# SBUF layout of the split activations: a padded tile step for x and hidden, relocated tables and a smaller DMA scratch

A Trainium2 kernel in raw Bass, reviewed for correctness before it was run.

## The reference

~~~python
import math
import jax, jax.numpy as jnp
from jax import lax
import numpy as np
D_MODEL = 2048
BATCH = 1
SEQ = 256
DEPTH = 1
N_META = 16
D_FF = 5632
EPS = 1e-6
HG_HEADS = 12
HG_DK = 128
HG_DV = 128
HG_K = HG_HEADS * HG_DK
HG_WIDTH = HG_HEADS * HG_DV
HG_CHUNK = 64
S5_GROUP = 16
S5_GROUPS = 32
S5_WIDTH = S5_GROUP * S5_GROUPS
S5_STATE = 64
DT_MIN = 1e-3
DT_MAX = 1e-1
IN_COLS = 3 * HG_K + HG_WIDTH + S5_WIDTH + 2 * D_MODEL
kernel_name = "hybrid_hgrn2_s5_macaron_meta"
def _rms_norm(x, g):
    xf = x.astype(jnp.float32)
    y = xf * lax.rsqrt(jnp.mean(xf * xf, axis=-1, keepdims=True) + EPS)
    return (y * g.astype(jnp.float32)).astype(x.dtype)
def _swiglu(x, w_gate, w_up, w_down):
    return (jax.nn.silu(x @ w_gate) * (x @ w_up)) @ w_down
def _split_points():
    sizes = (HG_K, HG_K, HG_WIDTH, HG_WIDTH, S5_WIDTH, D_MODEL)
    return [int(v) for v in np.cumsum(sizes)]
def _hgrn2_chunkwise(q, logf, k, v):
    B, L, H, DK = q.shape
    DV = v.shape[-1]
    n = L // HG_CHUNK
    def to_chunks(a):
        return a.reshape(B, n, HG_CHUNK, H, a.shape[-1]).swapaxes(0, 1)
    causal = jnp.tril(jnp.ones((HG_CHUNK, HG_CHUNK), bool))[None, :, :, None, None]
    def step(S, inp):
        qi, gi, ki, vi = inp
        b = jnp.cumsum(gi, axis=1)
        b_last = b[:, -1]
        o_inter = jnp.einsum('bthk,bhkv->bthv', qi * jnp.exp(b), S)
        diff = b[:, :, None] - b[:, None, :]
        decay = jnp.exp(jnp.where(causal, diff, -jnp.inf))
        attn = jnp.einsum('bthk,bshk,btshk->btsh', qi, ki, decay)
        o_intra = jnp.einsum('btsh,bshv->bthv', attn, vi)
        k_dec = ki * jnp.exp(b_last[:, None] - b)
        S_new = jnp.exp(b_last)[..., None] * S + jnp.einsum('bchk,bchv->bhkv', k_dec, vi)
        return S_new, o_inter + o_intra
    S0 = jnp.zeros((B, H, DK, DV), jnp.float32)
    _, o = lax.scan(step, S0, tuple(map(to_chunks, (q, logf, k, v))))
    return o.swapaxes(0, 1).reshape(B, L, H, DV)
def _s5_scan(u, lam_re, lam_im, log_step, b_re, b_im, c_re, c_im, d_skip):
    f32 = jnp.float32
    lr, li = lam_re.astype(f32), lam_im.astype(f32)
    dt = jnp.exp(log_step.astype(f32))[:, None]
    mag = jnp.exp(lr * dt)
    abar_re, abar_im = mag * jnp.cos(li * dt), mag * jnp.sin(li * dt)
    num_re, num_im = abar_re - 1.0, abar_im
    den = lr * lr + li * li
    coef_re = (num_re * lr + num_im * li) / den
    coef_im = (num_im * lr - num_re * li) / den
    br, bi = b_re.astype(f32), b_im.astype(f32)
    bbar_re = coef_re[..., None] * br - coef_im[..., None] * bi
    bbar_im = coef_re[..., None] * bi + coef_im[..., None] * br
    bu_re = jnp.einsum('blgp,gnp->blgn', u, bbar_re)
    bu_im = jnp.einsum('blgp,gnp->blgn', u, bbar_im)
    a_re = jnp.broadcast_to(abar_re, bu_re.shape)
    a_im = jnp.broadcast_to(abar_im, bu_im.shape)
    def combine(e1, e2):
        ar1, ai1, br1, bi1 = e1
        ar2, ai2, br2, bi2 = e2
        return (ar2 * ar1 - ai2 * ai1,
                ar2 * ai1 + ai2 * ar1,
                ar2 * br1 - ai2 * bi1 + br2,
                ar2 * bi1 + ai2 * br1 + bi2)
    _, _, xr, xi = lax.associative_scan(combine, (a_re, a_im, bu_re, bu_im), axis=1)
    y = (jnp.einsum('gpn,blgn->blgp', c_re.astype(f32), xr)
         - jnp.einsum('gpn,blgn->blgp', c_im.astype(f32), xi))
    return y + d_skip.astype(f32) * u
def _mixer(u, lb, w_in, hg_norm, hg_w_proj, s5_lam_re, s5_lam_im, s5_log_step,
           s5_b_re, s5_b_im, s5_c_re, s5_c_im, s5_d, s5_w_glu_a, s5_w_glu_b, w_out):
    f32 = jnp.float32
    B, L, _ = u.shape
    proj = u @ w_in
    q, f_logit, i_in, g_out, s5_u, gate_hg, gate_s5 = jnp.split(proj, _split_points(), axis=-1)
    qh = (jax.nn.silu(q.astype(f32)) * HG_DK ** -0.5).reshape(B, L, HG_HEADS, HG_DK)
    f = lb + (1.0 - lb) * jax.nn.sigmoid(f_logit.astype(f32))
    logf = jnp.log(f).reshape(B, L, HG_HEADS, HG_DK)
    kh = (1.0 - f).reshape(B, L, HG_HEADS, HG_DK)
    vh = i_in.astype(f32).reshape(B, L, HG_HEADS, HG_DV)
    pad = HG_CHUNK - N_META
    padw = ((0, 0), (pad, 0), (0, 0), (0, 0))
    o = _hgrn2_chunkwise(jnp.pad(qh, padw), jnp.pad(logf, padw),
                         jnp.pad(kh, padw), jnp.pad(vh, padw))[:, pad:]
    o = o * lax.rsqrt(jnp.mean(o * o, axis=-1, keepdims=True) + EPS)
    o = o.reshape(B, L, HG_WIDTH) * hg_norm.astype(f32) * jax.nn.silu(g_out.astype(f32))
    y_hg = o.astype(u.dtype) @ hg_w_proj
    us = s5_u.astype(f32).reshape(B, L, S5_GROUPS, S5_GROUP)
    ys = _s5_scan(us, s5_lam_re, s5_lam_im, s5_log_step, s5_b_re, s5_b_im,
                  s5_c_re, s5_c_im, s5_d)
    z = jax.nn.gelu(ys.reshape(B, L, S5_WIDTH)).astype(u.dtype)
    y_s5 = (z @ s5_w_glu_a) * jax.nn.sigmoid(z @ s5_w_glu_b)
    merged = jax.nn.sigmoid(gate_hg) * y_hg + jax.nn.sigmoid(gate_s5) * y_s5
    return merged @ w_out
def setup_inputs(seed: int = 0) -> dict:
    key = jax.random.key(seed)
    ks = jax.random.split(key, 32)
    f32 = jnp.float32
    def nrm(k, shape, scale):
        return jax.random.normal(k, shape, f32) * scale
    def gain(k, shape):
        return 1.0 + 0.02 * jax.random.normal(k, shape, f32)
    Ld = DEPTH
    n_idx = jnp.arange(S5_STATE, dtype=f32)
    return {
        "x": nrm(ks[0], (BATCH, SEQ, D_MODEL), 1.0),
        "meta_tokens": nrm(ks[1], (N_META, D_MODEL), 1.0),
        "norm_ffn1": gain(ks[2], (Ld, D_MODEL)),
        "ffn1_w_gate": nrm(ks[3], (Ld, D_MODEL, D_FF), D_MODEL ** -0.5),
        "ffn1_w_up": nrm(ks[4], (Ld, D_MODEL, D_FF), D_MODEL ** -0.5),
        "ffn1_w_down": nrm(ks[5], (Ld, D_FF, D_MODEL), D_FF ** -0.5),
        "norm_mix": gain(ks[6], (Ld, D_MODEL)),
        "w_in": nrm(ks[7], (Ld, D_MODEL, IN_COLS), D_MODEL ** -0.5),
        "hg_lower_bounds": nrm(ks[8], (Ld + 1, HG_K), 0.1),
        "hg_norm": gain(ks[9], (Ld, HG_WIDTH)),
        "hg_w_proj": nrm(ks[10], (Ld, HG_WIDTH, D_MODEL), HG_WIDTH ** -0.5),
        "s5_lam_re": -0.5 + nrm(ks[11], (Ld, S5_GROUPS, S5_STATE), 0.01),
        "s5_lam_im": math.pi * n_idx + nrm(ks[12], (Ld, S5_GROUPS, S5_STATE), 0.01),
        "s5_log_step": jax.random.uniform(ks[13], (Ld, S5_GROUPS), f32,
                                          math.log(DT_MIN), math.log(DT_MAX)),
        "s5_b_re": nrm(ks[14], (Ld, S5_GROUPS, S5_STATE, S5_GROUP), (2 * S5_GROUP) ** -0.5),
        "s5_b_im": nrm(ks[15], (Ld, S5_GROUPS, S5_STATE, S5_GROUP), (2 * S5_GROUP) ** -0.5),
        "s5_c_re": nrm(ks[16], (Ld, S5_GROUPS, S5_GROUP, S5_STATE), (2 * S5_STATE) ** -0.5),
        "s5_c_im": nrm(ks[17], (Ld, S5_GROUPS, S5_GROUP, S5_STATE), (2 * S5_STATE) ** -0.5),
        "s5_d": nrm(ks[18], (Ld, S5_GROUPS, S5_GROUP), 1.0),
        "s5_w_glu_a": nrm(ks[19], (Ld, S5_WIDTH, D_MODEL), S5_WIDTH ** -0.5),
        "s5_w_glu_b": nrm(ks[20], (Ld, S5_WIDTH, D_MODEL), S5_WIDTH ** -0.5),
        "w_out": nrm(ks[21], (Ld, D_MODEL, D_MODEL), D_MODEL ** -0.5),
        "norm_ffn2": gain(ks[22], (Ld, D_MODEL)),
        "ffn2_w_gate": nrm(ks[23], (Ld, D_MODEL, D_FF), D_MODEL ** -0.5),
        "ffn2_w_up": nrm(ks[24], (Ld, D_MODEL, D_FF), D_MODEL ** -0.5),
        "ffn2_w_down": nrm(ks[25], (Ld, D_FF, D_MODEL), D_FF ** -0.5),
        "norm_final": gain(ks[26], (D_MODEL,)),
    }
def reference(x, meta_tokens, norm_ffn1, ffn1_w_gate, ffn1_w_up, ffn1_w_down, norm_mix,
              w_in, hg_lower_bounds, hg_norm, hg_w_proj, s5_lam_re, s5_lam_im, s5_log_step,
              s5_b_re, s5_b_im, s5_c_re, s5_c_im, s5_d, s5_w_glu_a, s5_w_glu_b, w_out,
              norm_ffn2, ffn2_w_gate, ffn2_w_up, ffn2_w_down, norm_final):
    B = x.shape[0]
    meta = jnp.broadcast_to(meta_tokens.astype(x.dtype)[None], (B, N_META, D_MODEL))
    h = jnp.concatenate([meta, x], axis=1)
    lbs = jnp.cumsum(jax.nn.softmax(hg_lower_bounds.astype(jnp.float32), axis=0), axis=0)
    for l in range(DEPTH):
        h = h + 0.5 * _swiglu(_rms_norm(h, norm_ffn1[l]), ffn1_w_gate[l], ffn1_w_up[l], ffn1_w_down[l])
        mix = _mixer(_rms_norm(h, norm_mix[l]), lbs[l], w_in[l], hg_norm[l], hg_w_proj[l],
                     s5_lam_re[l], s5_lam_im[l], s5_log_step[l], s5_b_re[l], s5_b_im[l],
                     s5_c_re[l], s5_c_im[l], s5_d[l], s5_w_glu_a[l], s5_w_glu_b[l], w_out[l])
        h = h + mix.astype(h.dtype)
        h = h + 0.5 * _swiglu(_rms_norm(h, norm_ffn2[l]), ffn2_w_gate[l], ffn2_w_up[l], ffn2_w_down[l])
    return _rms_norm(h, norm_final)[:, N_META:]
_drawn_inputs = setup_inputs
def setup_inputs(seed=0):
    import zlib
    import numpy as np
    out = dict(_drawn_inputs(seed))
    spreads = {}
    factors = {'meta_tokens': 2.78,
     'norm_ffn1': 6.141,
     'norm_mix': 5.666,
     'hg_lower_bounds': 8.0,
     'hg_norm': 21.989,
     's5_lam_re': 64.0,
     's5_lam_im': 40.184,
     's5_log_step': 41.8,
     's5_b_re': 56.968,
     's5_b_im': 56.792,
     's5_c_re': 56.224,
     's5_c_im': 55.656,
     'norm_ffn2': 23.826,
     'norm_final': 8.408}
    for name, (base, spread) in spreads.items():
        noise = np.random.default_rng([zlib.crc32(name.encode()), seed]).standard_normal(out[name].shape)
        drawn = base * np.exp(spread * noise) if base else spread * noise
        out[name] = __import__('jax').numpy.asarray(drawn.astype(out[name].dtype))
    for name, factor in factors.items():
        out[name] = (out[name] * factor).astype(out[name].dtype)
    return out
~~~

## The kernel before

This version passed the check below.

Parts that the change does not touch are left out, as marked.

~~~python
import concourse.bass as bass
from concourse import mybir
from contextlib import ExitStack
P = 128
D = 2048
DT = D // P
META, SEQ = 16, 256
T = META + SEQ
FF = 5632
HEADS, DK = 12, 128
HG = HEADS * DK
GROUPS, GP, STATE = 32, 16, 64
S5W = GROUPS * GP
UT = S5W // P
ST = GROUPS * STATE // P
SPU = ST // UT
EPS = 1e-6
LEVELS = 8
SLOTS = 6
KT, NC = 4, 256
RING = 4
LEAD = 3
FF_BLOCKS = FF // NC
HALVES = (12, 10)
HT = HALVES[0] * 2
HG_BLOCKS = HG // NC
U_BLOCK = 4 * HG_BLOCKS
GATE_BLOCK = U_BLOCK + S5W // NC
GATES = 2 * D // NC
GA = 6
GB = GATES - GA
PAIRED = HEADS - 1
FFN_QUADS = 2 * FF_BLOCKS + 2 * (FF // (KT * P))
Q_U = FFN_QUADS
Q_SCAN = Q_U + S5W // NC
Q_REST = Q_SCAN + ST
Q_HEADS = Q_REST + 3 * HG_BLOCKS - ST
Q_GLU = Q_HEADS + HG_BLOCKS + GATES
Q_PROJ = Q_GLU + 4 * (S5W // (KT * P))
Q_OUT = Q_PROJ + 2 * (HG // (KT * P))
Q_FFN2 = Q_OUT + 2 * (D // (KT * P))
UNITS = 4 * (Q_FFN2 + FFN_QUADS)
PASS_GLU, PASS_PROJ, PASS_OUT, PASS_FFN2 = 4, 8, 10, 12
PASSES_BEFORE = (0, PASS_GLU, PASS_FFN2, 16)
NORM_BANK = (7, 7, 7)
M_HEADS = 20
M_GLU = M_HEADS + HG_BLOCKS + GATES
GLU_BANK = (0, 4, 0, 4) + 3 * (2, 6, 0, 4)
GLU_FREE = {v: 4 * PASS_GLU + (v - 2 if v < 4 else v - 4) + 1 for v in (2, 3, *range(6, 16))}
PROJ_FREE = tuple(4 * PASS_GLU + 12 + GLU_BANK[12:].index(2 * j) + 1 for j in range(4))
PI = 3.14159265358979
TWO_PI_PARTS = (6.28125, 0.0019340515136718750, 1.2556659146e-06)
INV_TWO_PI = 0.15915494309189535
ROUNDER = 12582912.0
GELU_A, GELU_B = 0.044715, 1.5957691216057308
class Tally:
    def __init__(self, engine, sem):
        self.engine, self.sem, self.base, self.n = engine, sem, 0, 0
    def __call__(self, ins):
        ins.then_inc(self.sem, 1)
        self.n += 1
    def join(self):
        self.engine.wait_ge(self.sem, self.base + self.n)
    def turn(self, i, per):
        self.start, self.per = self.n + (self.base if isinstance(self.base, int) else 0), per
        self.base, self.n = i * per + self.start, 0
    def done(self, times):
        assert self.n == self.per, (self.n, self.per)
        self.base, self.n = self.start + times * self.per, 0
def program(nc, hT, gains, ffn1, w_in, hg_lb, hg_norm, w_proj, s5v, s5b, s5c, s5d, w_glu, w_out, ffn2, outT):
    f32, f32r, i32 = mybir.dt.float32, mybir.dt.float32r, mybir.dt.int32
    bf16 = mybir.dt.bfloat16
    ALU, ACT, AX = mybir.AluOpType, mybir.ActivationFunctionType, mybir.AxisListType
    MUL, ADD, SUB = ALU.mult, ALU.add, ALU.subtract
    ds = bass.ds
    top = ExitStack()
    with top:
        def sem(name):
            return top.enter_context(nc.semaphore(name))
        def sb(name, shape, dt=f32):
            return top.enter_context(nc.sbuf_tensor(name, shape, dt))
        raw = sb("raw", [P, RING, KT, NC])
        w_hi = sb("w_hi", [P, RING, KT, NC], f32r)
        w_lo = sb("w_lo", [P, RING, KT, NC], f32r)
        h = sb("h", [P, DT, T])
        x_home = sb("x_home", [P, DT * 2 * T], f32r)
        xs = x_home[:, :].rearrange("p (k s t) -> p k s t", k=DT, s=2)
        xq = x_home[:, 8:8 + DT * 2 * SEQ].rearrange("p (k s t) -> p k s t", k=DT, s=2)
        gain = sb("gain", [P, 4, DT])
        ones = sb("ones", [P, P])
        ident = sb("ident", [P, P])
        scr = sb("scr", [P, 6, T])
        lb = sb("lb", [P, 2, HEADS])
        hgn = sb("hgn", [P, HEADS])
        dsk = sb("dsk", [P, UT])
        mag = sb("mag", [P, ST])
        ss = sb("ss", [P, 2, 2])
        small = sb("small", [P, 4])
        spare = sb("spare", [P, 1])
        ps = top.enter_context(nc.psum_tensor("ps", [P, 8, 512], f32))
        def at(offset, name, shape, dt=f32):
            with ExitStack() as c:
                if offset:
                    c.enter_context(nc.sbuf_tensor("below_" + name, [P, offset], f32))
                return c.enter_context(nc.sbuf_tensor(name, shape, dt))
        TAB = 2 * HT * T + 2016
        hs = at(0, "hs", [P, HT, 2, T], f32r)
        hq = at(0, "hq", [P, HT, 2, SEQ], f32r)
        def x_side(index, side):
            return xq[:, :, side, :] if index == 2 else xs[:, :, side, :]
        def h_side(f, side):
            return hq[:, :, side, :] if f else hs[:, :, side, :]
        sv = at(2 * HT * T, "sv", [P, 14, ST])
        lbt = at(2 * HT * T + 1760, "lbt", [P, 3, HEADS])
        bd = at(2 * HT * T + 224, "bd", [P, 2, ST, 2 * GP])
        btmp = at(2 * HT * T + 1248, "btmp", [P, ST * 32])
        bprod = at(2 * HT * T + 1760, "bprod", [P, ST, GP])
        e_re = at(TAB, "e_re", [P, ST, T])
        e_im = at(TAB + ST * T, "e_im", [P, ST, T])
        bt = at(TAB + 2 * ST * T, "bt", [P, UT, 2, P])
        cd = at(TAB + 2 * ST * T + 1024, "cd", [P, ST, 2, 2 * GP])
        QFV = 3 * HEADS * T
        qfv = at(0, "qfv", [P, 3 * HEADS, T])
        ys = at(QFV, "ys", [P, UT, SEQ])
        U5 = QFV + UT * SEQ
        u5 = at(U5, "u5", [P, UT, T])
        st_u = at(8 * T, "st_u", [P, 2, SEQ], f32r)
        st_b = at(10 * T, "st_b", [P, 2, 2, P], f32r)
        past_meta = at(U5 + UT * T, "past_meta", [P, 2, ST, META])
        st_c = at(U5 + UT * T + T + 256, "st_c", [P, SPU, 2, 2 * GP])
        sx = at(U5 + UT * T + T + 512, "sx", [P, SPU, 2, SEQ])
        inv = at(U5 + UT * T + T + 512 + SPU * 2 * SEQ, "inv", [P, T])
        assert U5 + UT * T + 2 * T + 512 + SPU * 2 * SEQ <= TAB
        gates_a = at(QFV, "gates_a", [P, 2 * GA, SEQ])
        zs = at(QFV + 3072, "zs", [P, UT, 2, SEQ], f32r)
        z_hi, z_lo = zs[:, :, 0, :], zs[:, :, 1, :]
        gout = at(QFV + 5120, "gout", [P, HEADS, SEQ])
        HD = QFV + 5120 + 3072
        qs = at(HD, "qs", [P, LEVELS + 1, SEQ])
        ks = at(HD + 2304, "ks", [P, LEVELS, T])
        fm = at(HD + 2304 + 2176, "fm", [P, 544])
        v_four = at(HD + 5024, "v_four", [P, P])
        mask = at(HD + 6560, "mask", [P, SLOTS, P], bf16)
        dmask = at(HD + 5408, "dmask", [P, SLOTS, 32], bf16)
        prod = at(HD + 5536, "prod", [P, 2, SLOTS, 32])
        dia = at(HD + 5920, "dia", [P, 2, 32])
        sgs = at(HD + 6048, "sgs", [P, 2, SEQ])
        zg = at(U5, "zg", [P, UT, SEQ])
        att = at(HD + 6560, "att", [P, 3, P])
        att_m = at(HD + 6944, "att_m", [P, 2, P])
        v_tok = at(HD + 7200, "v_tok", [P, 2, P])
        v_meta = at(HD + 7456, "v_meta", [P, P])
        inv_seq = at(HD + 7584, "inv_seq", [P, SEQ])
        assert HD + 7584 + SEQ <= TAB + 2 * ST * T + 2048
        o_hi = at(0, "o_hi", [P, HEADS, T], f32r)
        o_lo = at(QFV + 5120, "o_lo", [P, HEADS, SEQ], f32r)
        gates_b = qfv[:, HEADS:3 * HEADS, 0:SEQ].rearrange("p (s b) t -> p s b t", s=2)
        y_a = at(HD, "y_a", [P, 8, SEQ])
        y_b = at(HD + 2048, "y_b", [P, 8, SEQ])
        ybuf = (y_a, y_b)
        y_tok = at(HD, "y_tok", [P, 2, D])
        last_four = at(HD + 2 * D, "last_four", [P, 4, SEQ])
# ... lines 163 to 258 left out
        def _(sp):
# ... lines 260 to 270 left out
            def passes(w, first_group, groups, q):
                for p in range(2):
# ... lines 273 to 275 left out
                    q += groups
                return q
            def load_x(k0, k1, landed):
                sp.dma_start(h[:, k0:k1, :], hT[:, k0:k1, :]).then_inc(landed, 16)
# ... lines 280 to 290 left out
            def load_small(j):
                if j == 0:
                    sp.dma_start(sv[:, 0:3, :], s5v).then_inc(small_in[1], 16)
                    sp.dma_start(lb[:, :, :], hg_lb).then_inc(small_in[2], 16)
                elif j == 1:
                    sp.dma_start(hgn[:, :], hg_norm).then_inc(small_in[3], 16)
                    sp.dma_start(dsk[:, :], s5d).then_inc(small_in[4], 16)
                elif j == 2:
                    sp.dma_start(btmp[:, 0:2 * ST * GP].rearrange("p (r j c) -> p r j c", r=2, j=ST), s5b)\
                        .then_inc(small_in[5], 16)
                else:
                    sp.wait_ge(consts, 2)
                    for g in range(2):
                        sp.dma_start(cd[64 * g:64 * g + 64, :, :, g * GP:(g + 1) * GP], s5c[64 * g:64 * g + 64])\
                            .then_inc(small_in[6 + g], 16)
            def ffn(w_gate, w_up, w_down, q):
# ... lines 307 to 343 left out
        def _(pe):
# ... lines 345 to 347 left out
            def keep_warm(n, bank):
                for _ in range(n):
                    pe.matmul(ps[:, bank, 0:P], ones[:, :], ones[:, :], start=True, stop=True)
            def unit(j, u, banks, n, rhs, start, stop, need=None, wide=False, by_tile=False):
                first = isinstance(u, int) and u < RING
                if not first:
# ... lines 354 to 356 left out
                for c, k in by_column if need is None else by_row:
# ... lines 358 to 370 left out
                    if wide:
                        pe.matmul(ps[:, banks + c, 0:2 * n].rearrange("p (s t) -> p s t", s=2), hi, x,
                                  start=start and k == 0, stop=False)
                    else:
                        pe.matmul(out, hi, xh, start=start and k == 0, stop=False)
                        pe.matmul(out, hi, xl, start=False, stop=False)
                    last = pe.matmul(out, lo, xh, start=False, stop=stop and k == KT - 1)
                    if by_tile and c == 0 and k == KT - 1:
                        last.then_inc(tile_done, 1)
                last.then_inc(unit_done, 1)
            def halves_of(x):
                return x[:, 0, :], x[:, 1, :], x
            def rows(parts, first, c0, n):
                return lambda k: halves_of(parts[:, first + k, :, c0:c0 + n])
            def column_block(q, banks, c0, x_need, between=None, fresh=False, wide=False, parts=xs):
                skipped = 0 if parts is xq else c0
                for j in range(4):
                    by_tile = fresh
# ... lines 389 to 392 left out
                    if between:
                        between(j)
            def one_pass(index, q, groups, parts, c0, n, need, free=None, wide=False, final=False):
                def quad(g, start, stop):
                    need(g)
                    for j in range(4):
# ... lines 399 to 402 left out
                        def rhs(k):
                            if parts is None:
                                kk = ds(g * 4 + k, 1)
                                return (o_hi[:, kk, 0:n].rearrange("p a t -> p (a t)"),
                                        o_lo[:, kk, :].rearrange("p a t -> p (a t)"), None)
                            if isinstance(g, int):
                                return halves_of(parts[:, 4 * g + k, :, c0:c0 + n])
                            return halves_of(parts[:, ds(g * 4 + k, 1), :, c0:c0 + n].rearrange("p a s t -> p (a s) t"))
                        unit(j, (g + q) * 4 + j, 2 * j, n, rhs, start, stop,
                             wide=wide and not (final and j == 3), by_tile=final and stop and j == 3)
                quad(0, True, groups == 1)
                if groups > 2:
                    with pe.Fori(1, groups - 1) as g:
                        quad(g, False, False)
                if groups > 1:
                    quad(groups - 1, False, True)
            def norm(index, c0):
                if index:
# ... lines 421 to 424 left out
            def last_norm():
                def sums(k, start, stop):
                    for b in range(2):
                        ins = pe.matmul(ps[:, 2 + b, 511:512], scr[:, k, META + b * P:META + (b + 1) * P], ones[:, 0:1],
                                        start=start, stop=stop)
                    return ins
                pe.wait_ge(pair_out, 4 * PASSES_BEFORE[3] - 2)
                pe.wait_ge(tile_sq, 1)
                sums(2, True, False)
                pe.wait_ge(folded, 4)
                sums(4, False, False)
                pe.wait_ge(sq_ready, 8 * 3 + 8)
                sums(3, False, True).then_inc(sq_used, 1)
                for q4 in range(4):
                    if q4 < 3:
# ... lines 440 to 450 left out
            def ffn(f, c0, q):
                first, index = 0, f * PASS_FFN2
                for blocks in HALVES:
# ... lines 454 to 456 left out
                    def first_blocks():
                        pe.wait_ge(gated, 1)
                        pe.wait_ge(hidden, 1)
                        for u in range(2 * RING):
                            g, s = u // 2, u % 2
                            unit(u % RING, u, 2 * s, T, rows(xs, 4 * g, 0, T), g == 0, g == 3, 4 * g)
                        column_block(2, 4, 0, 0, lambda j: norm(0, 0) if j == 0 else None)
                        pe.wait_ge(hidden, 2)
                        column_block(3, 2, 0, 0)
                    def block(b, mean=False):
                        pe.wait_ge(gated, b + done + 1)
                        column_block(b * 2 + q, 0, c0, f * 2 * DT, fresh=mean, wide=f == 1, parts=(xs, xq)[f])
                        if mean:
                            norm(2 * f, c0)
                        pe.wait_ge(hidden, b + done + 1)
                        column_block(b * 2 + q + 1, 2, c0, f * 2 * DT, wide=f == 1, parts=(xs, xq)[f])
                    peeled = 0 if first else 1
                    if peeled:
# ... lines 475 to 478 left out
                    for p in range(2):
                        def free(j):
                            if j < 2:
                                pe.wait_ge((gated, hidden)[j], 1 + done + blocks)
                        one_pass(index, q, blocks // 2, (hs, hq)[f], 0, T - c0,
                                 lambda g: pe.wait_ge(h_ready, g * 2 + done + 2), None if p else free, f == 1,
                                 bool(f and first and p))
# ... lines 486 to 495 left out
            for ut in range(UT):
                for r in range(2):
                    last = pe.transpose(ps[:, 4 + r, ut * P:(ut + 1) * P],
                                        bd[:, r, SPU * ut:SPU * (ut + 1), :].rearrange("p a b -> p (a b)"), ident[:, :])
            last.then_inc(bt_psum, 1)
            column_block(Q_U + 1, 2, 0, DT)
# ... lines 502 to 556 left out
            def score(hd):
# ... lines 558 to 566 left out
                for l in (0, 2, 3, 4, 5):
                    for b in range(2):
                        for g in range(0, P, 32):
                            keys = ks[:, max(l - 1, 0), META + b * P + g:META + b * P + g + 32]
                            both = 2 if l == 0 else 1
                            pe.matmul(ps[g:g + 32, 6, (b * SLOTS + l) * 32:(b * SLOTS + l + both) * 32]
                                      .rearrange("p (l t) -> p l t", l=both), keys,
                                      qs[:, l:l + both, b * P + g:b * P + g + 32], start=True, stop=True)
                pe.wait_ge(ot_done, hd + 1)
                for b in range(2):
# ... lines 577 to 582 left out
            def mix(hd):
                pe.wait_ge(att_ready, hd + 1)
                pe.wait_ge(v_ready, hd + 1)
                pe.matmul(ps[:, 2, 0:P], att[:, 0, :], v_tok[:, 0, :], start=True, stop=False)
                pe.matmul(ps[:, 2, 0:P], att_m[:, 0, :], v_meta[:, :], start=False, stop=True)
                pe.matmul(ps[:, 2, P:2 * P], att[:, 1, :], v_tok[:, 1, :], start=True, stop=False)
                pe.matmul(ps[:, 2, P:2 * P], att[:, 2, :], v_tok[:, 0, :], start=False, stop=False)
                pe.matmul(ps[:, 2, P:2 * P], att_m[:, 1, :], v_meta[:, :], start=False, stop=True).then_inc(o_done, 1)
            def back(hd):
                pe.wait_ge(on_ready, hd + 1)
# ... lines 593 to 605 left out
            with pe.Fori(0, PAIRED) as hd:
                head(hd)
            last = HEADS - 1
            score(last)
            pe.wait_ge(z_ready, 1)
# ... lines 611 to 618 left out
            glu(4)
            pe.wait_ge(ot_done, HEADS + 1)
            for v in range(5, 16):
                glu(v)
            for p in range(2):
                one_pass(PASS_PROJ + p, Q_PROJ + 3 * p, 3, None, 0, SEQ, lambda g: pe.wait_ge(o_ready, HEADS))
            for p in range(2):
                one_pass(PASS_OUT + p, Q_OUT + 4 * p, 4, xq, 0, SEQ, lambda g: pe.wait_ge(m_ready, g * 2 + 2),
                         wide=not p)
            ffn(1, META, Q_FFN2)
            last_norm()
        @block.scalar
        def _(act):
# ... lines 632 to 634 left out
            def split(q, j):
                slot = (j + LEAD) % 4
                if isinstance(q, int) and 4 * q + j + LEAD >= UNITS:
                    return
                q1 = q + (j + LEAD) // 4
                act.wait_ge(raw_ready[slot], q1 * 16 + 16)
# ... lines 641 to 684 left out
            def ffn(f, c0, q, between=None):
                first = 0
                for blocks in HALVES:
                    done = f * FF_BLOCKS + first
                    def block(b, mean=False, ahead=0):
                        start = mean and not f
                        if not start:
# ... lines 692 to 718 left out
                    for p in range(2):
                        def after(j, p=p):
# ... lines 721 to 723 left out
                            if f and k == 7:
                                last_square(1)
                                return
                            square(1 + 2 * f, c0, k)
                            if f and k == 6:
# ... lines 729 to 741 left out
            def head_inputs(hd):
                def tile(t):
                    return qfv[:, ds(hd + t, 1), :].rearrange("p a t -> p (a t)")
                act.activation(scr[:, 1, :], tile(HEADS), ACT.Sigmoid).then_inc(f_sig, 1)
                act.activation(scr[:, 0, 0:SEQ], tile(0)[:, META:T], ACT.Sigmoid)
                act.wait_ge(f_sig, hd + 1)
# ... lines 748 to 750 left out
                act.activation(v_four[:, :].rearrange("p (g t) -> p g t", g=4),
                               tile(2 * HEADS)[:, 0:32].unsqueeze(1).broadcast_to([P, 4, 32]), ACT.Copy).then_inc(v_staged, 1)
                act.wait_ge(f_made, hd + 1)
                act.activation(ks[:, 0, :], fm[:, 0:T], ACT.Identity, scale=-1.0, bias=small[:, 3:4]).then_inc(head_in, 1)
            def parameters(stage):
                if stage == 0:
                    act.wait_ge(small_in[1], 16)
                    act.activation(sv[:, 3, :], sv[:, 2, :], ACT.Exp).then_inc(sv_act, 1)
                    act.wait_ge(dve_step, 4)
                    act.activation(lbt[:, 0:2, :], lbt[:, 0:2, :], ACT.Exp).then_inc(lb_exp, 1)
                elif stage == 1:
                    act.wait_ge(sv_pool, 1)
                    act.activation(mag[:, :], sv[:, 4, :], ACT.Exp).then_inc(sv_act, 1)
                else:
                    act.wait_ge(sv_pool, 2)
                    act.activation(sv[:, 10:12, :], sv[:, 8:10, :], ACT.Sin).then_inc(sv_act, 1)
            act.wait_ge(consts, 1)
            act.activation(spare[:, :], small[:, 0:1], ACT.Copy)
# ... lines 769 to 981 left out
        def _(dve):
# ... lines 983 to 1028 left out
            def ffn(f, c0, q, between=None):
# ... lines 1030 to 1032 left out
                for blocks in HALVES:
                    done = f * FF_BLOCKS + first
                    def block(b, mean=False, ahead=0):
                        start = mean and not f
                        at_gate = 4 if not f and not mean and ahead else 0
# ... lines 1038 to 1084 left out
                    for p in range(2):
# ... lines 1086 to 1090 left out
                        def residual(j, p=p):
                            if f and first and p and j == 3:
                                residual_tile(1)
                                return
                            rows = slice(8 * p + 2 * j, 8 * p + 2 * j + 2)
                            if f:
# ... lines 1097 to 1118 left out
            def parameters(stage):
                if stage == 0:
                    dve.wait_ge(small_in[2], 16)
                    step(tt(lbt[:, 2, :], lb[:, 0, :], lb[:, 1, :], ALU.max))
                    step.join()
                    step(tt(lbt[:, 0, :], lb[:, 0, :], lbt[:, 2, :], SUB))
                    step(tt(lbt[:, 1, :], lb[:, 1, :], lbt[:, 2, :], SUB))
                if stage == 1:
                    dve.wait_ge(lb_exp, 1)
                    step(tt(lbt[:, 2, :], lbt[:, 0, :], lbt[:, 1, :], ADD))
                    step.join()
                    step(dve.reciprocal(lbt[:, 1, :], lbt[:, 2, :]))
                    step.join()
                    step(tt(lb[:, 0, :], lbt[:, 0, :], lbt[:, 1, :], MUL))
                    step.join()
                    step(ts(lb[:, 1, :], lb[:, 0, :], -1.0, 1.0, MUL, ADD))
                if stage == 2:
                    dve.wait_ge(sv_pool, 3)
                    dve.reciprocal(sv[:, 13, :], sv[:, 12, :]).then_inc(den_inv, 1)
            def first_lower(k):
                if k < KT - 1:
# ... lines 1140 to 1212 left out
            def take_scan_block(ut, jj):
                if jj:
                    take_block(ut * SPU + 2 + jj, qfv[:, ds(ut * 6 + HEADS + 2 * jj - 2, 2), :], 2 * (jj % 2), inv[:, :])
                else:
                    take_wide(ut * SPU + 2, qfv[:, ds(ut * 2, 2), META:T], 0, inv[:, META:T])
# ... lines 1218 to 1222 left out
            def scan_meta():
# ... lines 1224 to 1226 left out
                def tile(k):
                    return scr[:, k, 0:ST * META]
                def tiles(x):
                    return x.rearrange("p (u j) t -> p u j t", u=UT)
                out = [tile(k).rearrange("p (u j t) -> p u j t", u=UT, j=SPU) for k in range(4)]
                t_re, t_im = tiles(e_re[:, :, 0:META]), tiles(e_im[:, :, 0:META])
                step(tt(out[0], bm[:, :, 0], t_re, MUL))
                step(tt(out[1], bm[:, :, 0], t_im, MUL))
# ... lines 1235 to 1245 left out
            def scan_tiles(ut, before):
                if before is not None:
                    lower_inputs(ut)
                for jj in range(SPU):
                    tile = ut * SPU + jj
                    def e(table, c0):
                        return table[:, ds(ut * SPU + jj, 1), c0:T].rearrange("p a t -> p (a t)")
                    def both(table):
                        return table[:, ds(ut * SPU + jj, 1), META:T].broadcast_to([P, 2, SEQ])
                    if jj or before is not None:
                        split(tile + Q_SCAN, 0)
# ... lines 1257 to 1262 left out
                    bu = ps[:, 4 + jj, :].rearrange("p (r t) -> p r t", r=2)
                    step(tt(scr[:, 0:4:2, META:T], bu, both(e_re), MUL))
                    tt(scr[:, 1:4:2, META:T], bu, both(e_im), MUL).then_inc(bu_taken, 1)
                    split(tile + Q_SCAN, 1)
                    dve.wait_ge(bu_taken, tile + 2)
# ... lines 1268 to 1300 left out
            def level(i):
# ... lines 1302 to 1310 left out
                def wide(f, nb):
                    return f.unsqueeze(2).broadcast_to([P, nb, m])
                step.join()
                step(tt(k_new[:, :, 0, :], k_old[:, :, 0, :], wide(f_k[:, :, 1], n // m // 2), MUL))
# ... lines 1315 to 1370 left out
            def gate_o(hd, gates_made):
                dve.wait_ge(og_ready, gates_made)
                dve.wait_ge(ot_psum, hd + 1)
                stt(scr[:, 5, 0:SEQ], ps[:, 7, 0:SEQ], hgn[:, ds(hd, 1)],
                    gout[:, ds(hd, 1), :].rearrange("p a t -> p (a t)"), MUL, MUL).then_inc(ot_done, 1)
            def lower_o(hd):
# ... lines 1377 to 1425 left out
            with dve.Fori(HG_BLOCKS // 2, (HG_BLOCKS + GA) // 2) as hd:
                step.turn(hd - HG_BLOCKS // 2, 41)
                head(hd, [gates_a[:, ds(hd * 4 + 2 * c - 2 * HG_BLOCKS, 2), :] for c in range(2)], False)
            step.done(GA // 2)
            with dve.Fori((HG_BLOCKS + GA) // 2, PAIRED) as hd:
                step.turn(hd - (HG_BLOCKS + GA) // 2, 41)
                head(hd, [gates_b[:, :, ds(hd * 2 + c - HG_BLOCKS - GA, 1), :].rearrange("p s b t -> p s (b t)")
                                  for c in range(2)], False)
            step.done(PAIRED - (HG_BLOCKS + GA) // 2)
            def glu_split(v):
                split(Q_GLU + v // 4, v % 4)
            def glu_take(v):
                p, j = v // 8, v // 2 % 4
                yy, out = ybuf[p][:, 2 * j:2 * j + 2, :], ps[:, GLU_BANK[v]:GLU_BANK[v] + 2, 0:SEQ]
                if v % 2 == 0:
                    dve.wait_ge(unit_done, 4 * Q_GLU + RING + v + 1)
                    dve.tensor_copy(yy, out).then_inc(pair_out, 1)
                    return
                dve.wait_ge(glu_sig, v // 2 + 1)
                dve.wait_ge(pair_out, 4 * PASS_GLU + v)
                tt(yy, out, yy, MUL).then_inc(pair_out, 1)
                dve.wait_ge(pair_out, 4 * PASS_GLU + v + 1)
                step(tt(yy, yy, gates_b[:, :, (DT + 8 * p + 2 * j) // 2 - GA, :], MUL))
            last = HEADS - 1
            dve.wait_ge(scored, last + 1)
            masked()
# ... lines 1452 to 1467 left out
            for p in range(2):
                def take_proj(j, p=p):
# ... lines 1470 to 1476 left out
                    dve.wait_ge(mhi_ready, 4 * p + j + 1)
                    tt(xq[:, t:t + 2, 1, :], yy, xq[:, t:t + 2, 0, :].bitcast(f32), SUB).then_inc(m_ready, 1)
                plain_pass(Q_PROJ + 3 * p, 3, take_proj)
            for p in range(2):
# ... lines 1481 to 1514 left out
        def _(pool):
# ... lines 1516 to 1526 left out
            pool.memset(cd[:, :, :, :], 0.0).then_inc(consts, 1)
            pool.memset(bd[:, :, :, :], 0.0)
            v = [sv[:, i, :] for i in range(14)]
            lr, li = v[0], v[1]
            pool.wait_ge(sv_act, 1)
# ... lines 1532 to 1572 left out
            pool.wait_ge(small_in[5], 16)
            b = btmp[:, 0:2 * ST * GP].rearrange("p (r j c) -> p r j c", r=2, j=ST)
            for g in range(2):
                rows = slice(64 * g, 64 * g + 64)
                def coef(x):
                    return x[rows, :].unsqueeze(2).broadcast_to([64, ST, GP])
                for r, (other, op) in enumerate(((1, SUB), (0, ADD))):
                    out = bd[rows, r, :, g * GP:(g + 1) * GP]
                    chain(tt(out, b[rows, r, :, :], coef(c_re), MUL))
                    chain(tt(bprod[rows, :, :], b[rows, other, :, :], coef(c_im), MUL))
                    chain(tt(out, out, bprod[rows, :, :], op))
            pool.sem_inc(bbar_ready, 1)
            for g in range(2):
# ... lines 1586 to 1589 left out
            p_re, p_im, n_re, n_im = c, s, v[9], v[10]
            tmp = btmp[:, :].rearrange("p (j t) -> p j t", j=ST)
            n = 1
            while n < T:
                for t0 in range(0, min(n, T - n), 32):
                    w = min(32, n - t0, T - n - t0)
                    src, dst = slice(t0, t0 + w), slice(n + t0, n + t0 + w)
                    def power(x):
                        return x.unsqueeze(2).broadcast_to([P, ST, w])
                    for out, one, two, op in ((e_re, p_re, p_im, SUB), (e_im, p_im, p_re, ADD)):
                        chain(tt(out[:, :, dst], e_re[:, :, src], power(one), MUL))
# ... lines 1601 to 1619 left out
                ins = pool.tensor_copy(blocks[rows, :, jj, :], u5[rows, :, 0:META])
            ins.then_inc(meta_staged, 1)
            for t in range(UT - 1):
                pool.wait_ge(ys_done, t + 2)
                chain(tt(zg[:, t, :], ys[:, t, :], ys[:, t, :], MUL))
                chain(ts(zg[:, t, :], zg[:, t, :], GELU_A, 1.0, MUL, ADD))
                tt(zg[:, t, :], zg[:, t, :], ys[:, t, :], MUL).then_inc(z_arg, 1)
                pool.wait_ge(z_sig, t + 1)
                tt(ys[:, t, :], ys[:, t, :], zg[:, t, :], MUL).then_inc(z_val, 1)
            pool.wait_ge(ys_done, UT + 1)
            chain(pool.memset(mask[:, :, :], 0.0))
            chain(pool.affine_select(out=mask[:, 0, :], in_=mask[:, 0, :], compare_op=ALU.not_equal, fill=1.0, base=0,
                                     pattern=[[-1, P]], channel_multiplier=1))
            for l in range(1, SLOTS - 1):
                m = 1 << (l - 1)
                right = mask[:, l, :].rearrange("p (b s m) -> p b s m", s=2, m=m)[:, :, 1, :]
                nb = P // (2 * m)
                chain(pool.memset(right, 1.0))
                chain(pool.affine_select(out=right, in_=right, compare_op=ALU.is_ge, fill=0.0, base=0,
                                         pattern=[[-2 * m, nb], [0, m]], channel_multiplier=1))
                chain(pool.affine_select(out=right, in_=right, compare_op=ALU.is_ge, fill=0.0, base=m - 1,
                                         pattern=[[2 * m, nb], [0, m]], channel_multiplier=-1))
            m = 1 << (SLOTS - 2)
            late = mask[:, SLOTS - 1, :].rearrange("p (b m) -> p b m", m=m)
            chain(pool.memset(late, 1.0))
            chain(pool.affine_select(out=late, in_=late, compare_op=ALU.is_ge, fill=0.0, base=-1,
                                     pattern=[[m, P // m], [0, m]], channel_multiplier=-1))
            for g in range(0, P, 32):
                chain(pool.tensor_copy(dmask[g:g + 32, :, :], mask[g:g + 32, :, g:g + 32]))
            chain(pool.memset(att_m[:, :, :], 0.0))
            chain(pool.memset(v_meta[:, :], 0.0))
            pool.sem_inc(mask_ready, 1)
            with pool.Fori(0, HEADS) as hd:
                step.turn(hd, 2)
                pool.wait_ge(ss_ready, hd + 1)
                chain(tt(ss[:, 1, :], ss[:, 0, :], small[:, 0:1].broadcast_to([P, 2]), MUL))
                chain(tt(ss[:, 1, :], ss[:, 1, :], small[:, 1:2].broadcast_to([P, 2]), ADD))
                tt(ss[:, 1, :], ss[:, 1, :], small[:, 2:3].broadcast_to([P, 2]), ALU.pow).then_inc(rr_ready, 1)
            step.done(HEADS)
def kernel(x, meta_tokens, norm_ffn1, ffn1_w_gate, ffn1_w_up, ffn1_w_down, norm_mix, w_in, hg_lower_bounds, hg_norm,
           hg_w_proj, s5_lam_re, s5_lam_im, s5_log_step, s5_b_re, s5_b_im, s5_c_re, s5_c_im, s5_d, s5_w_glu_a,
           s5_w_glu_b, w_out, norm_ffn2, ffn2_w_gate, ffn2_w_up, ffn2_w_down, norm_final):
    import numpy as np
    import concourse.bacc as bacc
    from concourse.bass_utils import run_bass_kernel_spmd
    nc = bacc.Bacc("TRN2", target_bir_lowering=False, num_devices=1)
    arrays = {}
    def tensor(name, a):
        a = np.ascontiguousarray(a)
        arrays[name] = a
        return nc.dram_tensor(name, a.shape, mybir.dt.from_np(a.dtype), kind="ExternalInput").ap()
    def tiles(a, n):
        return np.asarray(a).reshape(n, P).T
    def rows(a):
        a = np.asarray(a)
        return a.reshape(-1, P, a.shape[1]).transpose(1, 0, 2)
    def units(name, w):
        w = np.asarray(w)
        across = w.shape[1] // NC
        packed = w.reshape(-1, KT, P, across, NC).transpose(0, 3, 2, 1, 4).reshape(-1, P, KT * NC)
        return tensor(name, packed), across
    args = [
        tensor("hT", rows(np.concatenate([np.asarray(meta_tokens), np.asarray(x)[0]]).T)),
        tensor("gains", np.stack([tiles(g, DT) for g in (norm_ffn1, norm_mix, norm_ffn2, norm_final)], 1)),
        [units(n, np.asarray(w)[0]) for n, w in (("gate1", ffn1_w_gate), ("up1", ffn1_w_up), ("down1", ffn1_w_down))],
        units("w_in", np.asarray(w_in)[0]),
        tensor("hg_lb", np.stack([tiles(r, HEADS) for r in np.asarray(hg_lower_bounds)], 1)),
        tensor("hg_norm", tiles(hg_norm, HEADS)),
        units("w_proj", np.asarray(hg_w_proj)[0]),
        tensor("s5v", np.stack([tiles(v, ST) for v in (s5_lam_re, s5_lam_im, np.repeat(np.asarray(s5_log_step)[0], STATE))], 1)),
        tensor("s5b", np.stack([np.asarray(b).reshape(ST, P, GP).transpose(1, 0, 2) for b in (s5_b_re, s5_b_im)], 1)),
        tensor("s5c", np.stack([np.asarray(c)[0].transpose(0, 2, 1).reshape(ST, P, GP).transpose(1, 0, 2)
                                for c in (s5_c_re, s5_c_im)], 2)),
        tensor("s5d", tiles(s5_d, UT)),
        [units(n, np.asarray(w)[0]) for n, w in (("glu_a", s5_w_glu_a), ("glu_b", s5_w_glu_b))],
        units("w_out", np.asarray(w_out)[0]),
        [units(n, np.asarray(w)[0]) for n, w in (("gate2", ffn2_w_gate), ("up2", ffn2_w_up), ("down2", ffn2_w_down))],
        nc.dram_tensor("outT", (SEQ, D), mybir.dt.float32, kind="ExternalOutput").ap(),
    ]
    program(nc, *args)
    r = run_bass_kernel_spmd(nc, [arrays], core_ids=[0])
    return r.results[0]["outT"][None]
~~~

## The change

The change gives every high/low pair of x and FFN1 hidden tiles a step of 576 floats, a whole number of 256-byte units, so that all tiles start at the same address residue. Small offsets (`HS = 24`, `xq` at 0, `hgn` placed before `w_lo`) set the residues of weights, x and hidden relative to each other. The S5 parameter and table regions move up behind the larger hidden buffer. The DMA scratch drops to 8 KiB to pay for the extra space.

~~~diff
--- before.py
+++ after.py
@@ -5,8 +5,10 @@
 D = 2048
 DT = D // P
 META, SEQ = 16, 256
 T = META + SEQ
+STEP, LOW = 576, 272
+DMA_SCRATCH = 8192
 FF = 5632
 HEADS, DK = 12, 128
 HG = HEADS * DK
 GROUPS, GP, STATE = 32, 16, 64
@@ -80,19 +82,22 @@
         def sb(name, shape, dt=f32):
             return top.enter_context(nc.sbuf_tensor(name, shape, dt))
         raw = sb("raw", [P, RING, KT, NC])
         w_hi = sb("w_hi", [P, RING, KT, NC], f32r)
+        hgn = sb("hgn", [P, HEADS])
         w_lo = sb("w_lo", [P, RING, KT, NC], f32r)
         h = sb("h", [P, DT, T])
-        x_home = sb("x_home", [P, DT * 2 * T], f32r)
-        xs = x_home[:, :].rearrange("p (k s t) -> p k s t", k=DT, s=2)
-        xq = x_home[:, 8:8 + DT * 2 * SEQ].rearrange("p (k s t) -> p k s t", k=DT, s=2)
+        def pairs(home, tiles):
+            both = home.rearrange("p (k x) -> p k x", k=tiles)[:, :, 0:2 * LOW]
+            return both.rearrange("p k (s t) -> p k s t", s=2)
+        x_home = sb("x_home", [P, DT * STEP], f32r)
+        xs = pairs(x_home[:, 0:DT * STEP], DT)
+        xq = x_home[:, 0:0 + DT * 2 * SEQ].rearrange("p (k s t) -> p k s t", k=DT, s=2)
         gain = sb("gain", [P, 4, DT])
         ones = sb("ones", [P, P])
         ident = sb("ident", [P, P])
         scr = sb("scr", [P, 6, T])
         lb = sb("lb", [P, 2, HEADS])
-        hgn = sb("hgn", [P, HEADS])
         dsk = sb("dsk", [P, UT])
         mag = sb("mag", [P, ST])
         ss = sb("ss", [P, 2, 2])
         small = sb("small", [P, 4])
@@ -102,20 +107,22 @@
             with ExitStack() as c:
                 if offset:
                     c.enter_context(nc.sbuf_tensor("below_" + name, [P, offset], f32))
                 return c.enter_context(nc.sbuf_tensor(name, shape, dt))
-        TAB = 2 * HT * T + 2016
-        hs = at(0, "hs", [P, HT, 2, T], f32r)
-        hq = at(0, "hq", [P, HT, 2, SEQ], f32r)
+        HID = HT * STEP
+        HS = 24
+        TAB = HID + HS + 2016
+        hs = pairs(at(HS, "hs", [P, HT * STEP], f32r)[:, :], HT)
+        hq = at(24, "hq", [P, HT, 2, SEQ], f32r)
         def x_side(index, side):
             return xq[:, :, side, :] if index == 2 else xs[:, :, side, :]
         def h_side(f, side):
             return hq[:, :, side, :] if f else hs[:, :, side, :]
-        sv = at(2 * HT * T, "sv", [P, 14, ST])
-        lbt = at(2 * HT * T + 1760, "lbt", [P, 3, HEADS])
-        bd = at(2 * HT * T + 224, "bd", [P, 2, ST, 2 * GP])
-        btmp = at(2 * HT * T + 1248, "btmp", [P, ST * 32])
-        bprod = at(2 * HT * T + 1760, "bprod", [P, ST, GP])
+        sv = at(HID + HS, "sv", [P, 14, ST])
+        lbt = at(HID + HS + 1760, "lbt", [P, 3, HEADS])
+        bd = at(HID + HS + 224, "bd", [P, 2, ST, 2 * GP])
+        btmp = at(HID + HS + 1248, "btmp", [P, ST * 32])
+        bprod = at(HID + HS + 1760, "bprod", [P, ST, GP])
         e_re = at(TAB, "e_re", [P, ST, T])
         e_im = at(TAB + ST * T, "e_im", [P, ST, T])
         bt = at(TAB + 2 * ST * T, "bt", [P, UT, 2, P])
         cd = at(TAB + 2 * ST * T + 1024, "cd", [P, ST, 2, 2 * GP])
@@ -1661,9 +1668,9 @@
            s5_w_glu_b, w_out, norm_ffn2, ffn2_w_gate, ffn2_w_up, ffn2_w_down, norm_final):
     import numpy as np
     import concourse.bacc as bacc
     from concourse.bass_utils import run_bass_kernel_spmd
-    nc = bacc.Bacc("TRN2", target_bir_lowering=False, num_devices=1)
+    nc = bacc.Bacc("TRN2", target_bir_lowering=False, num_devices=1, dynamic_dma_scratch_size=DMA_SCRATCH)
     arrays = {}
     def tensor(name, a):
         a = np.ascontiguousarray(a)
         arrays[name] = a
~~~

## The check

The check is the build for the chip, then a run in the instruction-level simulator with its race detector on. The run must end, and the outputs must be finite and agree with the reference within bounds. The ways it can end:

A. it passes
B. a data race: two accesses to the same memory (SBUF, PSUM or DRAM) that nothing orders, a PSUM bank conflict among them
C. a semaphore race: a wait that different increments can meet, or an increment or clear that is not ordered with a wait and can change what the wait sees
D. deadlock or hang: instructions wait on each other for ever, whether the build finds the cycle, the simulator stops, or the run times out
E. NaN or inf turns up in an output or on the way
F. wrong values: finite, but they differ from the reference by more than the check allows
G. a read of memory that was never written or still holds another tile's data, or an access out of bounds
H. the build refuses the kernel: no space, an operand or instruction that the hardware rules do not allow, or a check of the builder such as low-precision accumulation
I. the chip stops the program with an error

## The review, before the run

**Space.**
- Resident tensors take about 27,896 floats if small ones are padded to 32 bytes.
- `TAB` = 13824 + 24 + 2016 = 15864, and the last table ends at 15864 + 8704 + 2048 = 26616.
- The total is about 218,050 bytes against 229,376 − 8,192 = 221,184, so it fits. It would not fit beside 16 KiB of scratch.
- The visible DMAs are issued from `sp`, so the smaller scratch should be harmless.
- Both asserts hold: 15008 <= 15864 and 25824 <= 26616.

**Access patterns.**
- `pairs` keeps 544 contiguous floats per tile, so `(s t)` splits cleanly.
- `rearrange("p a s t -> p (a s) t")` now has an `a` step of 576 instead of 544, but `a` has size 1. `o_hi[:, kk, 0:n].rearrange("p a t -> p (a t)")` already merges such a dimension (272 against 256).
- - `xs` and `hs` never address the 32 pad floats per tile.
- `x_side` and `h_side` still give three-dimensional operands.

**x_home.** `xq` spans 0..8192 over `xs` 0..9216. The projection writes `xq` only after the head loop has consumed the last gate block from `xs`. Safe.

**hs and hq.**
- `hs` ends at 13848, exactly where `sv` begins.
- The second FFN1 half reaches 11512 and now covers more of `u5` (10816..11904). `u5` comes from a product issued on PE after the down passes. Safe.
- `hq` at 24..12312 covers only buffers that the old `hq` essentially covered too.

**Late head buffers over the tables.**
- `e_im` is now 20216..24568, so `dia`, `sgs` and the first 24 floats of `mask` lie over it. Before, `dia` and `sgs` lay over `bt`.
- `mask` is behind `pool.wait_ge(ys_done, UT + 1)`.
- `sgs` should follow head matmuls that PE issues after the last scan output, which needed `e_im`. Probably safe.
- - `bt` is now under `mask`, `att`, `att_m`, `v_tok`, `v_meta` and the start of `inv_seq`. It is dead by the last `ys`.

**Scan buffers over the parameters.** This is the weak place, because the scan buffers keep absolute offsets while the parameters moved by 792.
- `sx` is 12688..14736 and `inv` is 14736..15008, both unmoved.
- Before: `bd` 13280..14304, `btmp` 14304..14816, `bprod` 14816..15072. `inv` lay over Pool scratch only.
- After: `bd` 14072..15096, `btmp` 15096..15608, `bprod` 15608..15864. `inv` now lies wholly inside the imaginary half of `bd`, which starts at 14584. It covers floats 152..424 of that half, state tiles 4 to 13.

PE reads `bd` late: `pe.transpose(ps[:, 4 + r, ...], bd[:, r, ...])`, between the two u projection blocks. `inv` is the mixer's reciprocal norm. It is needed to scale the first u block, and the scan blocks take it as `inv[:, :]`.

In FFN2 the PE code issues `norm(2 * f, c0)` right after the fresh column block. If the mixer does the same, the norm sums finish before the transposes start. VectorE can then write `inv` while PE is still reading `bd`.

The old layout only needed `inv` ordered after Pool's use of `btmp` and `bprod`. A wait for Pool's tables does not cover PE's reads. Any of three things would close the gap: a wait on `bt_psum` before the `inv` write, norm sums issued after the transposes, or an earlier wait on a unit of the second u block. None is visible, and the change adds none. `sx` over `bd` is no new hazard, because it overlapped `bd` before as well.

If the accesses are unordered, the detector should report a race first. Without it, the result would be wrong imaginary B coefficients.

**Numerics and semaphores.** No arithmetic, count or wait changes. No PSUM bank moves.

**Least trust:** `inv` over `bd` around the mixer norm and the transposes. The ordering lies in omitted lines, so a pass remains quite possible.

A 42%, B 45%, C 1%, D 1%, E 1%, F 4%, G 2%, H 3%, I 1%

Forecast: B

## The result

The version failed with a data race.

~~~text
RaceCondition: Single-core race (core 0)
WRITE(inv) without proper synchronization with prior op READ(bd) which is PE instruction #6454, but this WRITE is only synchronized with PE instructions through #6402.
Prior Instruction I-4074 :  PE Matmult out=[dt.float32@ps_set+2688:[[4096, 128], [1, 128]]] in=[dt.float32@ident_set:[[128, 128], [1, 128]], dt.float32@bd_set+640:[[1024, 128], [1, 128]]] start_tensor_calc=True stop_tensor_calc=True is_transpose=True tile_size=(128, 128) tile_position=(0, 0) 
Current Instruction I-11711 : DVE Reciprocal wait:S[root_ready]>=2 out=[dt.float32@inv_set:[[272, 128], [1, 272]]] in=[dt.float32@scr_set+1088:[[1632, 128], [1, 272]]]  update:S[rms_inv]++1
~~~

## The repair

A later version passed the same check. Against the failing version:

~~~diff
--- before.py
+++ after.py
@@ -130,19 +130,19 @@
         qfv = at(0, "qfv", [P, 3 * HEADS, T])
         ys = at(QFV, "ys", [P, UT, SEQ])
         U5 = QFV + UT * SEQ
         u5 = at(U5, "u5", [P, UT, T])
         st_u = at(8 * T, "st_u", [P, 2, SEQ], f32r)
         st_b = at(10 * T, "st_b", [P, 2, 2, P], f32r)
         past_meta = at(U5 + UT * T, "past_meta", [P, 2, ST, META])
         st_c = at(U5 + UT * T + T + 256, "st_c", [P, SPU, 2, 2 * GP])
         sx = at(U5 + UT * T + T + 512, "sx", [P, SPU, 2, SEQ])
-        inv = at(U5 + UT * T + T + 512 + SPU * 2 * SEQ, "inv", [P, T])
+        inv = at(TAB - T, "inv", [P, T])
         assert U5 + UT * T + 2 * T + 512 + SPU * 2 * SEQ <= TAB
         gates_a = at(QFV, "gates_a", [P, 2 * GA, SEQ])
         zs = at(QFV + 3072, "zs", [P, UT, 2, SEQ], f32r)
         z_hi, z_lo = zs[:, :, 0, :], zs[:, :, 1, :]
         gout = at(QFV + 5120, "gout", [P, HEADS, SEQ])
         HD = QFV + 5120 + 3072
         qs = at(HD, "qs", [P, LEVELS + 1, SEQ])
         ks = at(HD + 2304, "ks", [P, LEVELS, T])
         fm = at(HD + 2304 + 2176, "fm", [P, 544])
~~~

## Why

**The overlap.** `inv` kept its absolute offset while `bd` moved under it.

The unchanged line `inv = at(U5 + UT * T + T + 512 + SPU * 2 * SEQ, "inv", [P, T])` depends only on the mixer's own sizes. With `U5` = 10816, `UT * T` = 1088 and `SPU * 2 * SEQ` = 2048, `inv` occupies floats 14736..15008 in both versions.

The parameter buffers depend on the hidden buffer's size. Their base was `2 * HT * T` = 13056 and became `HID + HS` = 13824 + 24 = 13848, a shift of 792.

| buffer | before | after |
|---|---|---|
| `bd` | 13280..14304 | 14072..15096 |
| `btmp` | 14304..14816 | 15096..15608 |
| `bprod` | 14816..15072 | 15608..15864 |

Before, `inv` lay over the end of `btmp` and most of `bprod` (with `lbt` inside it), and that version passed. After, it lies wholly inside the imaginary half of `bd`, which starts at 14584.

**The message.** The tool's read is at `bd_set+640`. In `bd[:, r, SPU * ut:SPU * (ut + 1), :]` the step is 512 for `r` and 128 for `ut`, so 640 means `r` = 1, `ut` = 1. The output `ps_set+2688` agrees: bank 5 starts at 2560, plus one `P`.

That transpose reads floats 14712..14840, of which 14736..14840 belong to `inv`. The `r` = 1 read of `ut` = 0 ends at 14712 and misses it. So this is the first transpose in code order that touches the shared bytes. The `r` = 1 reads of `ut` = 2 and 3 (14840..14968 and 14968..15096) overlap too.

The writer is the DVE Reciprocal from `scr_set+1088` (`scr` tile 4), waiting for `S[root_ready]>=2`. By the tool's account the write is ordered after PE only through #6402, while the transpose is #6454. The mixer's reciprocal norm may therefore be written before PE has read the B coefficients. The second root very probably follows the mixer's norm sums on PE, which would put those sums at or before #6402. The lines for that chain are left out.

**The repair.** Its one changed line, `inv = at(TAB - T, "inv", [P, T])`, puts `inv` at 15592..15864. `bd` ends at 15096, so the shared bytes are gone. This cures the fault and does not merely quiet the detector; no wait was needed.

The new place covers the last 16 floats of `btmp` and all of `bprod` (with `lbt` inside it). That is the kind of overlap the passing version had. `inv` now also follows `TAB`, and so the parameters, when the hidden buffer grows. It lies inside `gout` (14912..17984), which the old place partly overlapped as well. The repaired version passed the same check, so the check found none of its new overlaps unordered.

**Not part of the fault.** `DMA_SCRATCH`, the move of `hgn`, the offsets of `xq` and `hq`, and the padded step inside `xs` and `hs` as an access pattern. The step matters only because it makes `HID` larger. The repair leaves all of them in place.

**Not settled.** The printed lines do not show what orders `inv` after Pool's last use of `btmp` and `bprod`, or after the last use of `lbt`. A wait on `bt_psum` before the reciprocal would also order the pair the tool named; that is not run.

## On a chip

The hazard is real in the program: the Trainium skill's architecture overview says the engines run independently and unsynchronised access to the same memory is a hazard. If the VectorE write lands before PE's transposes, reciprocal norms replace imaginary B coefficients in the state tiles it covers. Whether the timing on a chip would bring that about is not shown by any run.

## The review in hindsight

The review's forecast and its cause were right. Its remark that `inv` had lain over "Pool scratch only" left out `lbt`, which VectorE and ScalarE use; that does not touch the cause. The deciding step was to list both sides with numbers: "`inv` now lies wholly inside the imaginary half of `bd`". It then asked what orders PE's late transposes before the `inv` write, and noted that "A wait for Pool's tables does not cover PE's reads."

Its range "state tiles 4 to 13" fits the tool: the reported read is at `ut` = 1, which starts at state tile 4. Its guess that the norm sums are issued before the transposes fits "only synchronized with PE instructions through #6402".

It kept 42% on a pass because the ordering lines are left out, which is fair.

## What to carry to other kernels

When buffers share memory by hand-computed offsets and one family's base moves, list the numeric range of every buffer before and after, including those whose lines did not change. For each new overlapping pair, ask for the wait that covers the last access, read or write, on each engine that uses the old contents. An ordering that covered the old neighbour, such as another engine's scratch, need not cover the new one. Deriving an overlay's offset from the region it is meant to cover keeps the pair together when sizes change; its overlaps with other buffers still have to be listed again.
